# A change to a kernel

A Trainium2 kernel in raw Bass. Each change is traced through the code before it is run; then its result is given, and at the end why.

## The inputs

From the reference program:

~~~python
D_MODEL = 1024
BATCH = 1
SEQ = 512
DEPTH = 1
N_META = 16
HEAD_DIM = 64
SB_HEADS = D_MODEL // (2 * HEAD_DIM)
RW_HEADS = D_MODEL // (2 * HEAD_DIM)
SB_WIDTH = SB_HEADS * HEAD_DIM
RW_WIDTH = RW_HEADS * HEAD_DIM
DECAY_LORA = 64
AAA_LORA = 64
GATE_LORA = 128
RW_SHIFT_WIDTH = 3 * RW_WIDTH + DECAY_LORA + AAA_LORA + GATE_LORA
P_IN = 3 * SB_WIDTH + RW_SHIFT_WIDTH + 2 * D_MODEL
D_FF = -(-8 * D_MODEL // (3 * 256)) * 256
Q_BLOCK = 128
RMS_EPS = 1e-6
GN_EPS = 64e-5
kernel_name = 'hybrid_stickbreak_rwkv7_block'
_drawn_inputs = setup_inputs
def setup_inputs(seed: int = 0) -> dict:
    key = jax.random.key(seed)
    ks = jax.random.split(key, 26)
    nrm = lambda k, shape, s: jax.random.normal(k, shape, jnp.float32) * s
    L = DEPTH
    return {
        'x': nrm(ks[0], (BATCH, SEQ, D_MODEL), 1.0),
        'meta_tokens': nrm(ks[1], (N_META, D_MODEL), 1.0),
        'norm_mix_pre': 1.0 + nrm(ks[2], (L, D_MODEL), 0.05),
        'norm_mix_post': 1.0 + nrm(ks[3], (L, D_MODEL), 0.05),
        'w_in': nrm(ks[4], (L, D_MODEL, P_IN), D_MODEL ** -0.5),
        'rw_shift_mu': jax.random.uniform(ks[5], (L, RW_SHIFT_WIDTH), jnp.float32),
        'rw_decay_up': nrm(ks[6], (L, DECAY_LORA, RW_WIDTH), 0.5 * DECAY_LORA ** -0.5),
        'rw_decay_base': jax.random.uniform(ks[7], (L, RW_WIDTH), jnp.float32, -6.0, -1.0),
        'rw_aaa_up': nrm(ks[8], (L, AAA_LORA, RW_WIDTH), AAA_LORA ** -0.5),
        'rw_aaa_base': nrm(ks[9], (L, RW_WIDTH), 0.1),
        'rw_gate_up': nrm(ks[10], (L, GATE_LORA, RW_WIDTH), GATE_LORA ** -0.5),
        'rw_k_k': 0.85 + nrm(ks[11], (L, RW_WIDTH), 0.1),
        'rw_k_a': 1.0 + nrm(ks[12], (L, RW_WIDTH), 0.1),
        'rw_r_k': nrm(ks[13], (L, RW_HEADS, HEAD_DIM), 0.1),
        'rw_ln_gain': 1.0 + nrm(ks[14], (L, RW_WIDTH), 0.05),
        'rw_ln_bias': nrm(ks[15], (L, RW_WIDTH), 0.02),
        'w_branch_sb': nrm(ks[16], (L, SB_WIDTH, D_MODEL), SB_WIDTH ** -0.5),
        'w_branch_rw': nrm(ks[17], (L, RW_WIDTH, D_MODEL), RW_WIDTH ** -0.5),
        'w_out': nrm(ks[18], (L, D_MODEL, D_MODEL), D_MODEL ** -0.5),
        'norm_ffn_pre': 1.0 + nrm(ks[19], (L, D_MODEL), 0.05),
        'norm_ffn_post': 1.0 + nrm(ks[20], (L, D_MODEL), 0.05),
        'w_ffn_gate': nrm(ks[21], (L, D_MODEL, D_FF), D_MODEL ** -0.5),
        'w_ffn_up': nrm(ks[22], (L, D_MODEL, D_FF), D_MODEL ** -0.5),
        'w_ffn_down': nrm(ks[23], (L, D_FF, D_MODEL), D_FF ** -0.5),
    }
def setup_inputs(seed=0):
    import zlib
    import numpy as np
    out = dict(_drawn_inputs(seed))
    spreads = {}
    factors = {'rw_decay_up': 5.002, 'rw_aaa_base': 2.815, 'rw_ln_bias': 5.548}
    for name, (base, spread) in spreads.items():
        noise = np.random.default_rng([zlib.crc32(name.encode()), seed]).standard_normal(out[name].shape)
        drawn = base * np.exp(spread * noise) if base else spread * noise
        out[name] = __import__('jax').numpy.asarray(drawn.astype(out[name].dtype))
    for name, factor in factors.items():
        out[name] = (out[name] * factor).astype(out[name].dtype)
    return out
~~~

## The kernel

This version passes the check below. Parts that the changes do not touch are left out, as marked.

~~~python
from contextlib import ExitStack
import concourse.bass as bass
from concourse import mybir
F32 = mybir.dt.float32
F32R = mybir.dt.float32r
U8 = mybir.dt.uint8
ALU = mybir.AluOpType
ACT = mybir.ActivationFunctionType
P = 128
D = 1024
SEQ = 512
META = 16
T = META + SEQ
HALF = T // 2
KT = D // P
HD = 64
PAIRS = 4
C = 64
PAD = C - META
NC_ = 1 + SEQ // C
TP = NC_ * C
LEVELS = 6
DFF = 2816
FT = DFF // P
QB = SEQ // P
# ... lines 26 to 34 left out
K_ID, K_TRI, K_CTRI, K_BLK, K_LT, K_LE, K_IST, K_RST = 0, 128, 256, 384, 512, 576, 640, 704
NK = K_RST + T
NB = LEVELS * C
# ... lines 38 to 40 left out
ORDER = [("xwa", XWA, 0), ("xg", XG, 0)]
# ... lines 42 to 44 left out
N_IN = len(ORDER)
AHEAD = 3
MERGE = []
for _j in range(KT + AHEAD):
    if _j >= AHEAD:
        MERGE += [("branch", _j - AHEAD)]
    if _j < KT:
        MERGE += [("gate_sb", _j), ("gate_rw", _j)]
U_MIX = N_IN
U_OUT = U_MIX + 3 * KT
U_FFN = U_OUT + KT
U_DOWN = U_FFN + 2 * FT
N_UNITS = U_DOWN + FT
N_FFN_LOOP = 2 * FT // RAW
assert U_FFN % SPL == 0 and 2 * FT % RAW == 0 and RAW % SPL == 0
PREP_PE = ["decay", "aaa", "norm"]
# ... lines 61 to 74 stand in the diff
ATT_ITEMS = {**{f"Q{_j}": ([f"Q{_j}"], [f"z{_j}"], [], [f"m{_j}"] if _j < 4 else []) for _j in range(5)},
             "M": ([], [], ["min1", "min0"], []),
             "E1": ([], ["exp1"], [], []), "E0": ([], ["exp0"], [], []),
             "L1": ([], ["ln1"], ["max1"], []), "L0": ([], ["ln0"], ["max0"], []),
             "H1": ([], [], ["hi1", "lo1"], []), "H0": ([], [], ["hi0", "lo0"], []),
             **{f"C{_j}": ([f"C{_j}"], [], [f"s{_j}"], []) for _j in range(5)},
             "V1": ([], ["w1"], [], []), "V0": ([], ["w0", "wm"], [], []),
             "O": (["O"], ["o"], [], [])}
ITEMS = {"inv": INV_ITEMS, "seq": SEQ_ITEMS, "att": ATT_ITEMS}
# ... lines 84 to 92 left out
OUT_ORDER = (3, 0, 1, 2)
DOWN_ORDER = (2, 3, 0, 1)
# ... lines 95 to 103 left out
TAIL_FFN = ["silu", "act", "hi", "lo"]
TAIL_2_ACT = tail_steps([["sq_a", "sq_b", "root"]])
TAIL_2 = tail_steps([["gain_a", "mean_a", "gain_b", "rec", "res_a", "res_b"]])
FFN_AT = len(TAIL_1)
# ... lines 108 to 110 left out
def mixing_order():
    heads = 2 * PAIRS
    att = [("att", 0, f"Q{j}") for j in range(5)]
    for h in range(heads):
        for s in ("M", "E1", "O-", "E0", "L1", "L0", "H1", "Q0", "H0", "C3", "Q1", "C2", "Q2", "C1", "Q3", "V1",
                  "C0", "Q4", "C4", "V0"):
            if s == "O-":
                att += [("att", h - 1, "O")] if h else []
            elif s[0] == "Q":
                att += [("att", h + 1, s)] if h + 1 < heads else []
# ... lines 121 to 148 stand in the diff
def upto(steps, kind, n, step):
    return steps.index((kind, n, step)) + 1
def build(nc, x, meta, w_in, w_sb, w_rw, w_out, w_g, w_u, w_d, decay_up, aaa_up, gate_up,
          vecs, g_mix_pre, g_mix_post, g_ffn_pre, g_ffn_post, kf, kb, out):
    with ExitStack() as ctx:
        def sem(name):
            return ctx.enter_context(nc.semaphore(name))
# ... lines 156 to 158 left out
        def sb(name, shape, dt=F32):
            size = 1
            for n in shape[1:]:
                size *= n
            size *= 1 if dt == U8 else 4
            t = nc.alloc_sbuf_tensor_at(name, shape, dt, offset=cursor[0])
            cursor[0] += (size + 31) // 32 * 32
            assert cursor[0] <= end, (name, cursor[0], end)
            return t
# ... lines 168 to 173 left out
        bytes_ = sb("byte_masks", [P, NB], U8)
# ... lines 175 to 177 left out
        ident = consts[:, K_ID:K_ID + P]
        blk = consts[:, K_BLK:K_BLK + P]
        st_lt = consts[:, K_LT:K_LT + C]
        st_id = consts[:, K_IST:K_IST + C]
        st_le = consts[:, K_LE:K_LE + C]
# ... lines 183 to 191 left out
        qT = sb("qT", [P, PAIRS, SEQ])
        kv_at = cursor[0]
        kT = sb("kT", [P, PAIRS, T])
        vtok = sb("v_tok", [P, QB, 512])
        vmeta = sb("v_meta", [META, 512])
        ar = sb("a_r", [P, 2, PAIRS, TP])
        bk_at = cursor[0]
        bt = sb("b_t", [P, PAIRS, TP])
        kt = sb("k_t", [P, PAIRS, TP])
        vv = sb("v_t", [P, PAIRS, TP])
        sg = sb("sig_xg", [P, T])
        bonus = sb("bonus", [P, PAIRS, SEQ])
        pc = sb("p_chunk", [P, PAIRS, NC_])
# ... lines 205 to 230 left out
        cursor[0] = max(cursor[0], norm_end)
        vrow = sb("vec_rows", [NVEC, P])
        lora = sb("lora", [P, 512])
# ... lines 234 to 246 stand in the diff
        sp_ = sb("softplus", [P, NS])
        cursor[0] = sp_at
        sp_lo = sb("softplus_lo", [P, NS], F32R)
# ... lines 250 to 252 left out
        mg_hi = sb("merged_hi", [P, KT, SEQ], F32R)
        mg_lo = sb("merged_lo", [P, KT, SEQ], F32R)
        sig_t = [sb(f"sig_t{i}", [P, SEQ]) for i in range(2 * AHEAD)]
# ... lines 256 to 267 left out
        def at(offset, name, shape, dt=F32):
# ... lines 269 to 280 left out
        act_lo = sb("act_lo", [P, FT, SEQ], F32R)
        assert cursor[0] <= mix_at + 32768
        ztok2 = [at(act_at + 4096 * b, f"z_out{b}", [P, D]) for b in range(QB)]
        zsq = [sb(f"z_sq{i}", [P, 512]) for i in range(2 * QB)]
        assert cursor[0] <= act_at + (FT - HELD) * SEQ * 4
        psum = ctx.enter_context(nc.psum_tensor("psum", [P, 8, 512], F32))
        def bank(b, n=512):
            return psum[:, b, 0:n]
        def both(b):
# ... lines 290 to 295 stand in the diff
        gain_in = sem("gain_in")
        vec_in = sem("vec_in")
        const_in = sem("const_in")
# ... lines 299 to 315 left out
        in_out = sem("in_out")
# ... lines 317 to 326 left out
        mix_pe, mix_act, mix_dve, mix_pool = (sem(f"mix_{e}") for e in ("pe", "act", "dve", "pool"))
# ... lines 328 to 388 left out
        def products(u, w0, outs, xh, xl, kts, last=False):
# ... lines 390 to 392 left out
            for i, k in enumerate(kts):
                for w, xs in ((hi, xh), (hi, xl), (lo, xh)):
                    for o, (c0, c1) in outs:
                        mm = nc.tensor.matmul(o, w[:, (w0 + i) * P:(w0 + i + 1) * P], xs[:, k, c0:c1],
                                              start=(n == 0), stop=(n == total - 1))
                    n += 1
            return mm
        WIDTH = [SEQ - P * j for j in range(QB)] + [SEQ]
# ... lines 401 to 409 stand in the diff
            return slice(h * C, (h + 1) * C)
        def y_of(p):
            return ar[:, 0, p, C:TP]
        @block.sync
        def _(sp):
            sp.dma_start(xb[4][0:META, :], meta).then_inc(x_in[4], 16)
            sp.dma_start(xb[0][:], x[0:P, :]).then_inc(x_in[0], 16)
            sp.dma_start(g_row[:], g_mix_pre.to_broadcast([P, D])).then_inc(gain_in, 16)
            sp.dma_start(ident, kf[:, K_ID:K_ID + P]).then_inc(ident_in, 16)
# ... lines 419 to 423 left out
            for dst, src in ((masks_f[:], kb), (consts[:, K_TRI:NK], kf[:, K_TRI:NK]), (lora[0:64, :], decay_up),
                             (lora[64:P, :], aaa_up), (gup[:], gate_up)):
# ... lines 426 to 432 stand in the diff
                        sp.dma_start(grows[:, i, :], g.to_broadcast([P, D])).then_inc(rows_in, 16)
                    for b in OUT_ORDER:
                        sp.dma_start(resid[:, b, :], x[b * P:(b + 1) * P, :]).then_inc(resid_in, 16)
            with sp.Fori(0, N_FFN_LOOP) as i:
                for s in range(RAW):
                    sp.wait_ge(w_split, i * RAW + (U_FFN + s - RAW + 1))
# ... lines 439 to 453 left out
        def _(pool):
# ... lines 455 to 487 left out
            for t in zs:
                g.memset(t[:, OFF[4]:NS], 0.0).then_inc(mix_zero, 1)
            pool.wait_ge(mix_zero, N_ZERO)
            steps = 0
            for kind, n, item in MIXING:
                if any((kind, n, s) in MIX_POOL for s in ITEMS[kind][item][3]) and steps:
                    pool.wait_ge(mix_pool, steps)
                steps += sum((kind, n, s) in MIX_POOL for s in ITEMS[kind][item][3])
# ... lines 496 to 511 stand in the diff
                    pool.wait_ge(mix_act, upto(MIX_ACT, "att", h, f"z{j}"))
                    d = zs[h % 2][:, OFF[j]:OFF[j] + P]
                    g.affine_select(out=d, in_=d, compare_op=ALU.is_gt, fill=HIDDEN, base=0,
                                    pattern=[[1, P]], channel_multiplier=-1).then_inc(mix_pool, 1)
            pool.wait_ge(osb_h, 1)
            g.tensor_sub(osb_lo[:], qT[:], osb_hi[:].bitcast(F32)).then_inc(osb_l, 1)
            for item, r in LATE:
# ... lines 519 to 533 left out
        def _(act):
# ... lines 535 to 566 left out
            for u, (kind, f, p) in enumerate(ORDER):
# ... lines 568 to 616 left out
                if 19 <= u < 23:
                    act.wait_ge(v_tp, u - 18)
                    o = u - 19
                    s_.activation(vtok[:, :, P * o:P * o + P], quads(4, P), ACT.Copy).then_inc(v_out, 1)
                    s_.activation(vmeta[:, P * o:P * o + P], psum[0:META, 5, 0:P], ACT.Copy).then_inc(v_out, 1)
            act.wait_ge(mix_zero, N_ZERO)
# ... lines 623 to 644 stand in the diff
                    if s[0] == "Q":
# ... lines 646 to 652 stand in the diff
                        part = sp_[:, PART[int(s[1])]]
                        s_.activation(part, part, ACT.Exp).then_inc(mix_act, 1)
                    if s[0] == "L":
                        act.wait_ge(mix_act, upto(MIX_ACT, "att", h, f"exp{s[1]}"))
                        part = sp_[:, PART[int(s[1])]]
                        s_.activation(part, part, ACT.Ln, bias=1.0).then_inc(mix_act, 1)
                    if s == "V1":
                        act.wait_ge(mix_dve, upto(MIX_DVE, "att", h, "s2"))
                        w = z_h[:, OFF[2]:OFF[4]]
                        s_.activation(w, w, ACT.Exp).then_inc(mix_act, 1)
                    if s == "V0":
                        act.wait_ge(mix_dve, upto(MIX_DVE, "att", h, "s0"))
                        w = z_h[:, 0:OFF[2]]
                        s_.activation(w, w, ACT.Exp).then_inc(mix_act, 1)
                        act.wait_ge(mix_dve, upto(MIX_DVE, "att", h, "s4"))
                        w = z_h[0:META, OFF[4]:NS]
# ... lines 669 to 675 stand in the diff
                    act.wait_ge(mix_act, len(MIX_ACT))
                    act.wait_ge(mix_pool, len(MIX_POOL))
                    act.wait_ge(mix_pe, len(MIX_PE))
                    act.wait_ge(eps_ok, 2)
                    s_.activation(osb_hi[:], qT[:], ACT.Copy).then_inc(osb_h, 1)
# ... lines 681 to 779 left out
        def _(dve):
# ... lines 781 to 818 left out
            for u, (kind, f, p) in enumerate(ORDER):
# ... lines 820 to 851 left out
                if q in range(PAIRS) and step == 2:
# ... lines 853 to 863 left out
                    v_.tensor_scalar(kmod[:], a_gate[:], vcol[:, V_KA + q:V_KA + q + 1],
                                     vcol[:, NVEC + q:NVEC + q + 1], ALU.mult, ALU.add).then_inc(prep_dve, 1)
                    dve.wait_ge(prep_dve, after(PREP_DVE, q, "k_a"))
                    v_.tensor_mul(kmod[:], kmod[:], kp[q % 2][:]).then_inc(prep_dve, 1)
                    dve.wait_ge(prep_dve, after(PREP_DVE, q, "kmod"))
                    v_.scalar_tensor_tensor(rkp[:], rp[q % 2][:], vcol[:, V_RK + q:V_RK + q + 1], kmod[:],
# ... lines 870 to 907 stand in the diff
                    if h:
                        dve.wait_ge(mix_pe, upto(MIX_PE, "att", h - 1, "C4"))
                    for i in (1, 0):
                        v_.tensor_scalar(sp_[:, PART[i]], zs[h % 2][:, PART[i]], BIG_Z, None,
                                         ALU.min).then_inc(mix_dve, 1)
                if kind == "att" and s[0] == "L":
                    dve.wait_ge(mix_act, upto(MIX_ACT, "att", h, f"ln{s[1]}"))
# ... lines 915 to 922 left out
                if kind == "att" and s[0] == "C":
                    j = int(s[1])
                    rows = META if j == 4 else P
# ... lines 926 to 1049 left out
        def _(pe):
# ... lines 1051 to 1068 left out
            for u, (kind, f, p) in enumerate(ORDER):
# ... lines 1070 to 1082 left out
                if q in range(PAIRS) and step == 0:
# ... lines 1084 to 1086 left out
                    for i, (c0, c1) in enumerate(hv):
                        mm = t_.matmul(bank(4 + i, HALF), lora[0:64, q * P:q * P + P], twx[0:64, c0:c1], start=True, stop=True)
                    mm.then_inc(prep_pe, 1)
                if q - 1 in range(PAIRS) and step == 0:
                    pe.wait_ge(prep_dve, after(PREP_DVE, q - 1, "rk"))
                    for i, (c0, c1) in enumerate(hv):
                        mm = t_.matmul(bank(6 + i, HALF), blk, rkp[:, c0:c1], start=True, stop=True)
                    mm.then_inc(bonus_pe, 1)
                if q in range(PAIRS) and step == 1:
# ... lines 1096 to 1098 left out
                    for i, (c0, c1) in enumerate(hv):
                        mm = t_.matmul(bank(6 + i, HALF), lora[64:P, q * P:q * P + P], twx[64:P, c0:c1], start=True, stop=True)
                    mm.then_inc(prep_pe, 1)
                    pe.wait_ge(prep_act, after(PREP_ACT, q, "ksq"))
                    for i, (c0, c1) in enumerate(hv):
                        mm = t_.matmul(bank(4 + i, HALF), blk, ksq[:, c0:c1], start=True, stop=True)
                    mm.then_inc(prep_pe, 1)
                if 19 <= u < 23:
# ... lines 1107 to 1112 left out
                    for b4 in range(QB):
                        t_.transpose(quads(4, P)[:, b4, :], vst[o % 2][:, META + P * b4:META + P * b4 + P], ident)
                    t_.transpose(psum[0:META, 5, 0:P], vst[o % 2][:, 0:META], ident).then_inc(v_tp, 1)
            pe.wait_ge(in_out, N_IN - 1)
            pe.wait_ge(v_out, 2 * PAIRS)
            pe.wait_ge(prep_dve, PAIRS * len(PREP_DVE))
# ... lines 1119 to 1211 stand in the diff
                        if j == 3:
                            pe.wait_ge(mix_dve, upto(MIX_DVE, "att", h, "lo1"))
                        else:
                            i = 0 if j == 4 else j + 1
                            pe.wait_ge(mix_dve, upto(MIX_DVE, "att", h, f"s{i}"))
                            for part in (sp_hi, sp_lo):
                                t_.matmul(psum[:, CBANK, SEQ - WIDTH[i]:SEQ], tri_r[:, P:2 * P],
                                          part[:, OFF[i]:OFF[i] + WIDTH[i]], start=False, stop=False,
                                          skip_group_check=True)
                        for part in (sp_hi, sp_lo):
                            mm = t_.matmul(psum[0:kn, CBANK, SEQ - WIDTH[j]:SEQ], tri_r[0:kn, 0:kn],
                                           part[0:kn, OFF[j]:OFF[j] + WIDTH[j]], start=(j == 3 and part is sp_hi),
# ... lines 1224 to 1231 stand in the diff
                        for j in range(QB):
                            mm = t_.matmul(ps[:, SEQ - WIDTH[j]:SEQ], vtok[:, j, vc], z_h[:, OFF[j]:OFF[j] + WIDTH[j]],
                                           start=False, stop=(j == QB - 1))
                        mm.then_inc(mix_pe, 1)
            for kind, i in LATE:
                if kind == "osb":
                    pe.wait_ge(mix_act, len(MIX_ACT))
                    pe.wait_ge(mix_dve, len(MIX_DVE))
# ... lines 1240 to 1322 left out
            early, late = DOWN_ORDER[:2], DOWN_ORDER[2:]
            turns = [(k, b) for bs in (early, late) for k in range(2) for b in bs] + \
                    [(k, b) for k in range(2, FT - HELD) for b in DOWN_ORDER]
            for k, b in turns:
# ... lines 1327 to 1329 left out
                mm = block_products(U_DOWN + k, k, b, act_hi, act_lo, range(2), FT)
                if b == DOWN_ORDER[-1]:
                    mm.then_inc(w_used, 1)
            for b in DOWN_ORDER:
                for h in range(2):
                    for k in range(FT - HELD, FT):
                        if b == DOWN_ORDER[0] and h == 0:
                            pe.wait_ge(w_split, U_DOWN + k + 1)
                        mm = block_products(U_DOWN + k, k, b, act_hi, act_lo, (h,), FT)
                    mm.then_inc(blocks_done, 1)
def tables():
    import numpy as np
    i = np.arange(P)
    row, col = i[:, None], i[None, :]
# ... lines 1344 to 1350 left out
    f[:, K_LE:K_LE + C] = s <= t
    f[:, K_IST:K_IST + C] = s == t
# ... lines 1353 to 1359 stand in the diff
    import concourse.bacc as bacc
    from concourse.bass_utils import run_bass_kernel_spmd
# ... lines 1362 to 1380 left out
~~~

## The check

Each version is built for the chip and then run in the instruction-level simulator with its race detector on. The run must end, and the outputs must be finite and agree with the reference within bounds. A version can fail by a data race, a semaphore race, a deadlock, NaN or inf, wrong values, a read of memory that it has not written, or a refusal by the build. The simulator fills memory that was never written with NaN and refuses most reads of bytes that still belong to an earlier tile.

## Change 1, to the kernel above

~~~diff
--- before.py
+++ after.py
@@ -61,14 +61,13 @@
 PREP_ACT = ["sig", "ksq", "aaa", "inc", "inv", "exc", "rnorm"]
 PREP_DVE = ["csum", "max", "recip", "kkn", "a", "bneg", "b", "k_a", "kmod", "rk"]
 PREP_POOL = ["csum_x", "kk", "chunk", "r", "k"]
-INV_ITEMS = {"A": (["A"], [], ["aab", "xt0", "arb"], ["ixt"]),
-             **{f"W{_j}": ([f"W{_j}"], [f"w{_j}"], [], []) for _j in range(1, LEVELS)},
-             **{f"Y{_j}": ([f"Y{_j}"], [], [f"xt{_j}"], []) for _j in range(1, LEVELS)},
-             **{f"R{_j}": ([f"R{_j}"], [f"x{_j}"], [], []) for _j in range(LEVELS - 1)}}
-SEQ_ITEMS = {"B": ([], [], [], ["bh"]),
-             "F": (["F", "T0"], ["bh"], ["aak", "ark"], []),
-             "K": ([], [], [], ["kh"]),
-             "T": (["T1", "T2"], ["kh"], ["v"], []),
+BATCHES = [tuple(range(c, min(c + 2, NC_))) for c in range(0, NC_, 2)]
+INV_ITEMS = {"A": (["A", "L"], [], ["x0", "aab"], ["ident"]),
+             **{f"W{_j}": ([f"W{_j}", f"R{_j - 1}"], [f"w{_j}", f"xt{_j - 1}"], [], []) for _j in range(1, LEVELS)},
+             **{f"Y{_j}": ([f"Y{_j}"], [], [f"x{_j}"], []) for _j in range(1, LEVELS)}}
+SEQ_ITEMS = {"F": (["F", "RB"], [], ["aak", "ark", "arb"], []),
+             "B": ([], [], [], ["bh", "kh"]),
+             "T": (["T0", "T1", "T2"], ["bh", "kh"], ["v"], []),
              "Z": (["Z"], ["z"], [], []),
              "SA": (["SA"], ["sa"], ["decay"], []),
              "S": (["OUT", "S"], ["out"], ["s"], [])}
@@ -121,28 +120,30 @@
             else:
                 att += [("att", h, s)]
     att += [("att", heads - 1, "O")]
-    inverse = ["A", "R0"] + [f"{s}{j}" for j in range(1, LEVELS) for s in ("W", "Y", "R")][:-1]
-    half = len(inverse) // 2
-    rounds = half * (NC_ - 1) + len(inverse) + 2
+    inverse = ["A"] + [f"{s}{j}" for j in range(1, LEVELS) for s in ("W", "Y")]
+    n = len(inverse)
+    lines = {}
+    for b, chunks in enumerate(BATCHES):
+        for k, item in enumerate(inverse):
+            lines.setdefault(n * b + k, []).append(("inv", b, item))
+        for e, c in enumerate(chunks):
+            for at, item in ((-3, "F"), (-3, "B"), (-2, "T"), (-1, "Z"), (0, "SA"), (1, "S")):
+                lines.setdefault(n * (b + 1) + 5 * e + at, []).append(("seq", c, item))
+    rounds = max(lines) + 1
     order = []
     taken = 0
     for r in range(rounds):
-        seq = []
-        for c in range(NC_):
-            for at, item in ((-7, "B"), (-6, "F"), (-6, "K"), (-4, "T"), (-3, "Z"), (0, "SA"), (1, "S")):
-                if r == half * c + len(inverse) + at:
-                    seq.append(("seq", c, item))
-        lots = [[("inv", c, inverse[r - half * c]) for c in range(e, NC_, 2) if 0 <= r - half * c < len(inverse)]
-                for e in range(2)] + [seq]
+        lots = lines[r] + [None]
         for i, lot in enumerate(lots):
-            order += lot
-            upto = (3 * r + i + 1) * len(att) // (3 * rounds)
-            order += att[taken:upto]
-            taken = upto
+            order += [lot] if lot else []
+            upto = (len(lots) * r + i + 1) * len(att) // (len(lots) * rounds)
+            order += att[taken:max(taken, upto)]
+            taken = max(taken, upto)
     return order
 MIXING = mixing_order()
 LAST_C = NC_ - 1
 LEFT_OUT = [("seq", LAST_C, s) for s in ("T0", "T1", "S", "bh", "kh", "decay", "s")]
+LEFT_OUT += [("inv", b, s) for b in range(len(BATCHES)) for s in (f"R{LEVELS - 1}",)]
 MIX_PE, MIX_ACT, MIX_DVE, MIX_POOL = (
     [(kind, n, step) for kind, n, item in MIXING for step in ITEMS[kind][item][e] if (kind, n, step) not in LEFT_OUT]
     for e in range(4))
@@ -234,13 +235,12 @@
         cursor[0] = mix_at
         def st(name):
             return sb(name, [P, PAIRS, C])
-        xt = [st(f"xt{i}") for i in range(3)]
-        arb = [st(f"arb{i}") for i in range(3)]
-        xx = [st(f"x{i}") for i in range(2)]
-        ww = [st(f"w{i}") for i in range(2)]
-        aab = [st(f"aab{i}") for i in range(2)]
-        aak, ark, bh, kh, v_tm, z_st, sa_st, s_st = (
-            st(n) for n in ("aak", "ark", "bh", "kh", "v_tm", "z_st", "sa_st", "s_st"))
+        def batch(name):
+            return sb(name, [P, 2, 4, C])
+        xt = [batch(f"xt{i}") for i in range(2)]
+        aab, xx, ww = (batch(n) for n in ("aab", "x_inv", "w_inv"))
+        arb, aak, ark, bh, kh, v_tm, z_st, sa_st, s_st = (
+            st(n) for n in ("arb", "aak", "ark", "bh", "kh", "v_tm", "z_st", "sa_st", "s_st"))
         NS = 1280 + SEQ
         zs = [sb(f"scores{i}", [P, NS]) for i in range(2)]
         sp_at = cursor[0]
@@ -290,6 +290,10 @@
             return psum[:, b:b + 2, 0:HALF]
         def halves(ap):
             return ap.rearrange("p (a b) -> p a b", a=2)
+        def sides(b, c0, m, n=C, n0=0, n1=C):
+            return psum[:, b:b + 2, c0:c0 + m * n].rearrange("p b (m n) -> p b m n", n=n)[:, :, :, n0:n1]
+        def by_side(ap):
+            return ap.rearrange("p (b q) n -> p b q n", b=2)
         def quads(b, n):
             return psum[:, b, 0:PAIRS * n].rearrange("p (q n) -> p q n", q=PAIRS)
         ident_in = sem("ident_in")
@@ -401,9 +405,8 @@
         OFF = [sum(WIDTH[:j]) for j in range(QB + 1)]
         KEYS = [(META + P * j, P) for j in range(QB)] + [(0, META)]
         PART = (slice(0, NS // 2), slice(NS // 2, NS))
-        I0, I1 = (0, 2), (1, 3)
-        S0, S1 = 4, 5
-        CBANK, QBANK = 6, 7
+        IB, SB_ = 0, 2
+        CBANK, QBANKS = 4, (5, 6)
         def cols(c):
             return slice(c * C, (c + 1) * C)
         def head(h):
@@ -426,7 +429,7 @@
                 sp.dma_start(dst, src).then_inc(const_in, 16)
             for u in range(2, U_FFN):
                 load_unit(sp, u)
-                if u == U_FFN - 3:
+                if u == U_FFN - 1:
                     sp.wait_ge(w_used, U_OUT)
                     sp.wait_ge(mrg_dve, 4 * KT)
                     for i, g in enumerate((g_mix_post, g_ffn_pre, g_ffn_post)):
@@ -496,16 +499,14 @@
                 c = h = n
                 e = c % 2
                 if (kind, item) == ("inv", "A"):
-                    if c >= 3:
-                        pool.wait_ge(mix_pe, upto(MIX_PE, "seq", c - 3, "SA"))
-                    g.tensor_copy(xt[c % 3][:], st_id.unsqueeze(1).to_broadcast([P, PAIRS, C])).then_inc(mix_pool, 1)
+                    if n:
+                        pool.wait_ge(mix_pe, upto(MIX_PE, "inv", n - 1, f"R{LEVELS - 2}"))
+                    g.tensor_copy(xx[:].rearrange("p b m n -> p (b m) n"),
+                                  st_id.unsqueeze(1).to_broadcast([P, 8, C])).then_inc(mix_pool, 1)
                 if (kind, item) == ("seq", "B") and c != LAST_C:
-                    pool.wait_ge(mix_pe, upto(MIX_PE, "inv", c, "A"))
+                    pool.wait_ge(mix_pe, upto(MIX_PE, "seq", c, "RB"))
                     pcb = pc[:, :, c:c + 1].to_broadcast([P, PAIRS, C])
                     g.tensor_tensor(bt[:, :, cols(c)], bt[:, :, cols(c)], pcb, ALU.mult).then_inc(mix_pool, 1)
-                if (kind, item) == ("seq", "K") and c != LAST_C:
-                    pool.wait_ge(mix_pe, upto(MIX_PE, "seq", c, "F"))
-                    pcb = pc[:, :, c:c + 1].to_broadcast([P, PAIRS, C])
                     g.tensor_tensor(kt[:, :, cols(c)], kt[:, :, cols(c)], pcb, ALU.mult).then_inc(mix_pool, 1)
                 if kind == "att" and item[0] == "Q" and item != "Q4":
                     j = int(item[1])
@@ -623,22 +624,25 @@
             for kind, n, s in MIXING:
                 c = h = n
                 e = c % 2
-                if kind == "inv" and s[0] in "RW":
-                    act.wait_ge(mix_pe, upto(MIX_PE, "inv", c, s))
-                    dst, bnk = (xx[e], I1[e]) if s[0] == "R" else (ww[e], I0[e])
-                    s_.activation(dst[:], quads(bnk, C), ACT.Copy).then_inc(mix_act, 1)
-                if kind == "seq":
-                    for name, it, bnk, dst in (("T0", "F", S1, bh), ("T1", "T", S0, kh)):
-                        if s == it and c != LAST_C:
-                            act.wait_ge(mix_pe, upto(MIX_PE, "seq", c, name))
-                            s_.activation(dst[:], quads(bnk, C), ACT.Copy).then_inc(mix_act, 1)
-                    for name, bnk, dst in (("Z", S0, z_st), ("SA", S1, sa_st)):
-                        if s == name:
-                            act.wait_ge(mix_pe, upto(MIX_PE, "seq", c, name))
-                            s_.activation(dst[:], quads(bnk, C), ACT.Copy).then_inc(mix_act, 1)
-                    if s == "S":
-                        act.wait_ge(mix_pe, upto(MIX_PE, "seq", c, "OUT"))
-                        s_.activation(ar[:, 0, :, cols(c)], quads(S0, C), ACT.Copy).then_inc(mix_act, 1)
+                if kind == "inv" and s[0] == "W":
+                    j = int(s[1])
+                    m = 2 * len(BATCHES[n])
+                    act.wait_ge(mix_pe, upto(MIX_PE, "inv", n, f"R{j - 1}"))
+                    s_.activation(ww[:, :, 0:m, :], sides(IB, 0, m), ACT.Copy).then_inc(mix_act, 1)
+                    s_.activation(xt[n % 2][:, :, 0:m, :], sides(IB, 256, m), ACT.Copy).then_inc(mix_act, 1)
+                if kind == "seq" and s == "T" and c != LAST_C:
+                    act.wait_ge(mix_pe, upto(MIX_PE, "seq", c, "T2"))
+                    s_.activation(by_side(bh[:]), sides(SB_, 0, 2), ACT.Copy).then_inc(mix_act, 1)
+                    s_.activation(by_side(kh[:]), sides(SB_, 128, 2), ACT.Copy).then_inc(mix_act, 1)
+                if kind == "seq" and s == "Z":
+                    act.wait_ge(mix_pe, upto(MIX_PE, "seq", c, "Z"))
+                    s_.activation(by_side(z_st[:]), sides(SB_, 0, 2), ACT.Copy).then_inc(mix_act, 1)
+                if kind == "seq" and s == "SA":
+                    act.wait_ge(mix_pe, upto(MIX_PE, "seq", c, "SA"))
+                    s_.activation(by_side(sa_st[:]), sides(SB_, 0, 2), ACT.Copy).then_inc(mix_act, 1)
+                if kind == "seq" and s == "S":
+                    act.wait_ge(mix_pe, upto(MIX_PE, "seq", c, "OUT" if c == LAST_C else "S"))
+                    s_.activation(by_side(ar[:, 0, :, cols(c)]), sides(SB_, 0, 2), ACT.Copy).then_inc(mix_act, 1)
                 if kind == "att":
                     hp, hr = h // 2, h % 2
                     z_h = zs[h % 2]
@@ -646,7 +650,7 @@
                         j = int(s[1])
                         rows = META if j == 4 else P
                         act.wait_ge(mix_pe, upto(MIX_PE, "att", h, s))
-                        s_.activation(z_h[0:rows, OFF[j]:OFF[j] + WIDTH[j]], psum[0:rows, QBANK, 0:WIDTH[j]],
+                        s_.activation(z_h[0:rows, OFF[j]:OFF[j] + WIDTH[j]], psum[0:rows, QBANKS[j % 2], 0:WIDTH[j]],
                                       ACT.Copy).then_inc(mix_act, 1)
                     if s[0] == "E":
                         act.wait_ge(mix_dve, upto(MIX_DVE, "att", h, f"min{s[1]}"))
@@ -669,7 +673,7 @@
                         s_.activation(w, w, ACT.Exp).then_inc(mix_act, 1)
                     if s == "O":
                         act.wait_ge(mix_pe, upto(MIX_PE, "att", h, "O"))
-                        s_.activation(qT[hr * HD:(hr + 1) * HD, hp, :], psum[hr * HD:(hr + 1) * HD, QBANK, :],
+                        s_.activation(qT[hr * HD:(hr + 1) * HD, hp, :], psum[hr * HD:(hr + 1) * HD, QBANKS[1], :],
                                       ACT.Copy).then_inc(mix_act, 1)
             for kind, i in LATE:
                 if kind == "osb":
@@ -870,38 +874,42 @@
                                             ALU.mult, ALU.mult).then_inc(prep_dve, 1)
             dve.wait_ge(mix_zero, N_ZERO)
             v_.tensor_copy(tri_r[:], consts[:, K_TRI:K_TRI + 2 * P]).then_inc(tri_ok, 1)
-            def pairs_of(ap):
-                return ap.unsqueeze(1).to_broadcast([P, PAIRS, ap.shape[1]])
+            def sides_of(ap, m):
+                return ap.unsqueeze(1).unsqueeze(1).to_broadcast([P, 2, m, ap.shape[1]])
             for kind, n, s in MIXING:
                 c = h = n
                 e = c % 2
                 if kind == "inv" and s == "A":
-                    dve.wait_ge(mix_pe, upto(MIX_PE, "inv", c, "A"))
-                    ab, rb = quads(I0[e], P)[:, :, 0:C], quads(I0[e], P)[:, :, C:P]
-                    v_.tensor_tensor(aab[e][:], ab, pairs_of(st_lt), ALU.mult).then_inc(mix_dve, 1)
-                    dve.wait_ge(mix_pool, upto(MIX_POOL, "inv", c, "ixt"))
-                    v_.copy_predicated(xt[c % 3][:], pairs_of(bytes_[:, 0:C]), ab).then_inc(mix_dve, 1)
-                    v_.tensor_tensor(arb[c % 3][:], rb, pairs_of(st_le), ALU.mult).then_inc(mix_dve, 1)
+                    m = 2 * len(BATCHES[n])
+                    dve.wait_ge(mix_pe, upto(MIX_PE, "inv", n, "L"))
+                    dve.wait_ge(mix_pool, upto(MIX_POOL, "inv", n, "ident"))
+                    v_.copy_predicated(xx[:, :, 0:m, :], sides_of(bytes_[:, 0:C], m), sides(IB, 256, m)).then_inc(mix_dve, 1)
+                    v_.tensor_tensor(aab[:, :, 0:m, :], sides(IB, 0, m), sides_of(st_lt, m), ALU.mult).then_inc(mix_dve, 1)
                 if kind == "inv" and s[0] == "Y":
-                    dve.wait_ge(mix_pe, upto(MIX_PE, "inv", c, s))
-                    m = int(s[1]) * C
-                    v_.copy_predicated(xt[c % 3][:], pairs_of(bytes_[:, m:m + C]), quads(I1[e], C)).then_inc(mix_dve, 1)
+                    m = 2 * len(BATCHES[n])
+                    dve.wait_ge(mix_pe, upto(MIX_PE, "inv", n, s))
+                    c0 = int(s[1]) * C
+                    dst = xt[n % 2] if s == f"Y{LEVELS - 1}" else xx
+                    v_.copy_predicated(dst[:, :, 0:m, :], sides_of(bytes_[:, c0:c0 + C], m), sides(IB, 0, m)).then_inc(mix_dve, 1)
                 if kind == "seq" and s == "F":
-                    dve.wait_ge(mix_pe, upto(MIX_PE, "seq", c, "F"))
-                    ak, rk = quads(S0, P)[:, :, 0:C], quads(S0, P)[:, :, C:P]
-                    v_.tensor_tensor(aak[:], ak, pairs_of(st_lt), ALU.mult).then_inc(mix_dve, 1)
-                    v_.tensor_tensor(ark[:], rk, pairs_of(st_le), ALU.mult).then_inc(mix_dve, 1)
+                    dve.wait_ge(mix_pe, upto(MIX_PE, "seq", c, "RB"))
+                    ak, rk = sides(SB_, 0, 2, P), sides(SB_, 0, 2, P, C, P)
+                    v_.tensor_tensor(by_side(aak[:]), ak, sides_of(st_lt, 2), ALU.mult).then_inc(mix_dve, 1)
+                    v_.tensor_tensor(by_side(ark[:]), rk, sides_of(st_le, 2), ALU.mult).then_inc(mix_dve, 1)
+                    v_.tensor_tensor(by_side(arb[:]), sides(SB_, 256, 2), sides_of(st_le, 2), ALU.mult).then_inc(mix_dve, 1)
                 if kind == "seq" and s == "T":
                     dve.wait_ge(mix_pe, upto(MIX_PE, "seq", c, "T2"))
-                    v_.tensor_copy(v_tm[:], quads(S1, C)).then_inc(mix_dve, 1)
+                    if c != LAST_C:
+                        dve.wait_ge(mix_act, upto(MIX_ACT, "seq", c, "kh"))
+                    v_.tensor_copy(by_side(v_tm[:]), sides(SB_, 256, 2)).then_inc(mix_dve, 1)
                 if kind == "seq" and s == "SA" and c != LAST_C:
                     dve.wait_ge(mix_pe, upto(MIX_PE, "seq", c, "SA"))
                     pcb = pc[:, :, c:c + 1].to_broadcast([P, PAIRS, C])
                     v_.tensor_tensor(z_st[:], s_st[:], pcb, ALU.mult).then_inc(mix_dve, 1)
                 if kind == "seq" and s == "S" and c != LAST_C:
-                    dve.wait_ge(mix_pe, upto(MIX_PE, "seq", c, "S"))
+                    dve.wait_ge(mix_act, upto(MIX_ACT, "seq", c, "out"))
                     dve.wait_ge(mix_dve, upto(MIX_DVE, "seq", c, "decay"))
-                    v_.tensor_tensor(s_st[:], quads(S1, C), z_st[:], ALU.add).then_inc(mix_dve, 1)
+                    v_.tensor_tensor(by_side(s_st[:]), sides(SB_, 128, 2), by_side(z_st[:]), ALU.add).then_inc(mix_dve, 1)
                 if kind == "att" and s == "M":
                     dve.wait_ge(mix_act, upto(MIX_ACT, "att", h, "z4"))
                     dve.wait_ge(mix_pool, upto(MIX_POOL, "att", h, "m3"))
@@ -1119,93 +1127,122 @@
             pe.wait_ge(bonus_dve, PAIRS)
             pe.wait_ge(mix_zero, N_ZERO)
             pe.wait_ge(w_split, U_MIX + 1)
-            def heads(outs, terms):
-                for p in range(PAIRS):
-                    for i, (w, m) in enumerate(terms):
-                        for hd in (head(0), head(1)):
-                            mm = t_.matmul(outs[hd, p, :], w(hd, p), m(hd, p), start=(i == 0), stop=(i == len(terms) - 1))
+            def rows(p, hd, moved):
+                return head(hd ^ (p // 2 & moved))
+            def heads(bnk, c0, n, moved, terms):
+                def one(p, i, first, last):
+                    at, w, m = terms[i]
+                    o0 = c0 + p % 2 * n
+                    for hd in range(2):
+                        k = rows(p, hd, at)
+                        mm = t_.matmul(psum[rows(p, hd, moved), bnk + p // 2, o0:o0 + n], w(k, p), m(k, p),
+                                       start=first, stop=last, skip_group_check=True)
+                    return mm
+                own = [i for i, t in enumerate(terms) if t[0] == moved]
+                across = [i for i, t in enumerate(terms) if t[0] != moved]
+                mixed = len(own) > 0 and len(across) > 0
+                if mixed:
+                    for p in (2, 3):
+                        for i in own:
+                            one(p, i, p == 2 and i == own[0], False)
+                rest = across or own
+                for q in range(2):
+                    for i in range(len(terms)):
+                        mm = one(q, i, q == 0 and i == 0, i == len(terms) - 1)
+                        if i < len(rest):
+                            mm = one(2 + q, rest[i], not mixed and q == 0 and i == 0, i == len(rest) - 1)
                 return mm
             def whole(t):
-                return lambda hd, p: t[hd, p, :]
-            def identity(hd, p):
-                return st_id[hd, :]
+                return lambda k, p: t[k, p, :]
+            def identity(k, p):
+                return st_id[k, :]
+            def of_batch(t, e):
+                return lambda k, p: t[k, p // 2, 2 * e + p % 2, :]
             LAST = LEVELS - 1
             pe.wait_ge(tri_ok, 1)
             for kind, n, s in MIXING:
                 c = h = n
-                e = c % 2
-                at_c = lambda t: lambda hd, p: t[hd, p, cols(c)]
-                a_and_r = lambda hd, p: ar[hd, :, p, cols(c)]
+                if kind == "inv":
+                    chunks = BATCHES[n]
+                    x_t = xt[n % 2]
                 if kind == "inv" and s == "A":
-                    if c == 1:
-                        pe.wait_ge(in_out, N_IN)
-                    if c >= 2:
-                        pe.wait_ge(mix_act, upto(MIX_ACT, "inv", c - 2, f"w{LAST}"))
-                    heads(quads(I0[e], P), [(at_c(bt), a_and_r)]).then_inc(mix_pe, 1)
-                if kind == "inv" and s[0] == "R":
-                    pe.wait_ge(mix_dve, upto(MIX_DVE, "inv", c, f"xt{s[1]}"))
-                    heads(quads(I1[e], C), [(whole(xt[c % 3]), identity)]).then_inc(mix_pe, 1)
+                    if n:
+                        pe.wait_ge(mix_dve, upto(MIX_DVE, "inv", n - 1, f"x{LAST}"))
+                    for e, c in enumerate(chunks):
+                        mm = heads(IB, 2 * C * e, C, 1, [(0, lambda k, p: bt[k, p, cols(c)], lambda k, p: ar[k, 0, p, cols(c)])])
+                    mm.then_inc(mix_pe, 1)
+                    for e, c in enumerate(chunks):
+                        mm = heads(IB, 256 + 2 * C * e, C, 1, [(0, lambda k, p: ar[k, 0, p, cols(c)], lambda k, p: bt[k, p, cols(c)])])
+                    mm.then_inc(mix_pe, 1)
                 if kind == "inv" and s[0] == "W":
                     j = int(s[1])
-                    pe.wait_ge(mix_act, upto(MIX_ACT, "inv", c, f"x{j - 1}"))
-                    if j == 1:
-                        pe.wait_ge(mix_dve, upto(MIX_DVE, "inv", c, "arb"))
-                    heads(quads(I0[e], C), [(whole(aab[e]), whole(xx[e]))]).then_inc(mix_pe, 1)
+                    pe.wait_ge(mix_dve, upto(MIX_DVE, "inv", n, "aab" if j == 1 else f"x{j - 1}"))
+                    for e in range(len(chunks)):
+                        mm = heads(IB, 2 * C * e, C, 0, [(1, of_batch(aab, e), of_batch(xx, e))])
+                    mm.then_inc(mix_pe, 1)
+                    for e in range(len(chunks)):
+                        mm = heads(IB, 256 + 2 * C * e, C, 0, [(1, of_batch(xx, e), identity)])
+                    mm.then_inc(mix_pe, 1)
                 if kind == "inv" and s[0] == "Y":
-                    pe.wait_ge(mix_act, upto(MIX_ACT, "inv", c, f"w{s[1]}"))
-                    heads(quads(I1[e], C), [(whole(ww[e]), whole(xt[c % 3]))]).then_inc(mix_pe, 1)
+                    pe.wait_ge(mix_act, upto(MIX_ACT, "inv", n, f"xt{int(s[1]) - 1}"))
+                    for e in range(len(chunks)):
+                        if s == f"Y{LAST}":
+                            mm = heads(IB, 2 * C * e, C, 0, [(0, of_batch(ww, e), of_batch(x_t, e))])
+                        else:
+                            mm = heads(IB, 2 * C * e, C, 1, [(0, of_batch(x_t, e), of_batch(ww, e))])
+                    mm.then_inc(mix_pe, 1)
                 if kind == "seq" and s == "F":
-                    if c:
+                    if c == 0:
+                        pe.wait_ge(in_out, N_IN)
+                    else:
                         pe.wait_ge(mix_act, upto(MIX_ACT, "seq", c - 1, "out"))
-                    heads(quads(S0, P), [(at_c(kt), a_and_r)]).then_inc(mix_pe, 1)
-                    if c != LAST_C:
-                        pe.wait_ge(mix_pool, upto(MIX_POOL, "seq", c, "bh"))
-                        if c:
-                            pe.wait_ge(mix_dve, upto(MIX_DVE, "seq", c - 1, "s"))
-                        heads(quads(S1, C), [(at_c(bt), identity)]).then_inc(mix_pe, 1)
+                        pe.wait_ge(mix_dve, upto(MIX_DVE, "seq", c - 1, "s"))
+                    heads(SB_, 0, P, 1, [(0, lambda k, p: kt[k, p, cols(c)], lambda k, p: ar[k, :, p, cols(c)])]).then_inc(mix_pe, 1)
+                    heads(SB_, 256, C, 1, [(0, lambda k, p: bt[k, p, cols(c)], lambda k, p: ar[k, 1, p, cols(c)])]).then_inc(mix_pe, 1)
                 if kind == "seq" and s == "T":
-                    pe.wait_ge(mix_dve, upto(MIX_DVE, "seq", c, "ark"))
+                    pe.wait_ge(mix_dve, upto(MIX_DVE, "seq", c, "arb"))
                     if c != LAST_C:
                         pe.wait_ge(mix_pool, upto(MIX_POOL, "seq", c, "kh"))
-                        heads(quads(S0, C), [(at_c(kt), identity)]).then_inc(mix_pe, 1)
-                        pe.wait_ge(mix_act, upto(MIX_ACT, "seq", c, "bh"))
-                    elif c:
-                        pe.wait_ge(mix_dve, upto(MIX_DVE, "seq", c - 1, "s"))
-                    heads(quads(S1, C), [(at_c(vv), identity)]).then_inc(mix_pe, 1)
+                        heads(SB_, 0, C, 1, [(0, lambda k, p: bt[k, p, cols(c)], identity)]).then_inc(mix_pe, 1)
+                        heads(SB_, 128, C, 1, [(0, lambda k, p: kt[k, p, cols(c)], identity)]).then_inc(mix_pe, 1)
+                    heads(SB_, 256, C, 1, [(0, lambda k, p: vv[k, p, cols(c)], identity)]).then_inc(mix_pe, 1)
                 if kind == "seq" and s == "Z":
-                    if c != LAST_C:
-                        pe.wait_ge(mix_act, upto(MIX_ACT, "seq", c, "kh"))
                     pe.wait_ge(mix_dve, upto(MIX_DVE, "seq", c, "v"))
-                    a_c = lambda hd, p: ar[hd, 0, p, cols(c)]
-                    heads(quads(S0, C), [(a_c, whole(s_st)), (whole(aak), whole(v_tm))][0 if c else 1:]).then_inc(mix_pe, 1)
+                    a_c = lambda k, p: ar[k, 0, p, cols(c)]
+                    heads(SB_, 0, C, 0, [(0, a_c, whole(s_st)), (1, whole(aak), whole(v_tm))][0 if c else 1:]).then_inc(mix_pe, 1)
                 if kind == "seq" and s == "SA":
+                    b, e = divmod(c, 2)
                     pe.wait_ge(mix_act, upto(MIX_ACT, "seq", c, "z"))
-                    pe.wait_ge(mix_dve, upto(MIX_DVE, "inv", c, f"xt{LAST}"))
-                    heads(quads(S1, C), [(whole(xt[c % 3]), whole(z_st))]).then_inc(mix_pe, 1)
+                    pe.wait_ge(mix_dve, upto(MIX_DVE, "inv", b, f"x{LAST}"))
+                    heads(SB_, 0, C, 1, [(0, of_batch(xt[b % 2], e), whole(z_st))]).then_inc(mix_pe, 1)
                     if c == LAST_C:
                         products(U_MIX, 0, [(bank(0), (META, T))], h_hi, h_lo, range(KT)).then_inc(w_used, 1)
                 if kind == "seq" and s == "S":
                     pe.wait_ge(mix_act, upto(MIX_ACT, "seq", c, "sa"))
-                    r_c = lambda hd, p: ar[hd, 1, p, cols(c)]
-                    heads(quads(S0, C), [(whole(s_st), r_c), (whole(v_tm), whole(ark)),
-                                         (whole(sa_st), whole(arb[c % 3]))][0 if c else 1:]).then_inc(mix_pe, 1)
+                    r_c = lambda k, p: ar[k, 1, p, cols(c)]
+                    heads(SB_, 0, C, 0, [(0, whole(s_st), r_c), (1, whole(v_tm), whole(ark)),
+                                         (1, whole(sa_st), whole(arb))][0 if c else 1:]).then_inc(mix_pe, 1)
                     if c == LAST_C:
                         continue
-                    heads(quads(S1, C), [(whole(bh), whole(sa_st)), (whole(kh), whole(v_tm))]).then_inc(mix_pe, 1)
+                    heads(SB_, 128, C, 0, [(1, whole(bh), whole(sa_st)), (1, whole(kh), whole(v_tm))]).then_inc(mix_pe, 1)
                 if kind == "att":
                     hp, hr = h // 2, h % 2
-                    rows = slice(hr * HD, (hr + 1) * HD)
+                    lanes = slice(hr * HD, (hr + 1) * HD)
                     if s[0] == "Q":
                         j = int(s[1])
                         k0, kn = KEYS[j]
-                        if j:
-                            pe.wait_ge(mix_act, upto(MIX_ACT, "att", h, f"z{j - 1}"))
-                        elif h >= 2:
-                            pe.wait_ge(mix_act, upto(MIX_ACT, "att", h - 2, "o"))
-                        elif h:
-                            pe.wait_ge(mix_act, upto(MIX_ACT, "att", 0, "z4"))
-                        t_.matmul(psum[0:kn, QBANK, 0:WIDTH[j]], kT[rows, hp, k0:k0 + kn],
-                                  qT[rows, hp, SEQ - WIDTH[j]:SEQ], start=True, stop=True).then_inc(mix_pe, 1)
+                        if j >= 2:
+                            pe.wait_ge(mix_act, upto(MIX_ACT, "att", h, f"z{j - 2}"))
+                        elif h and j == 0:
+                            pe.wait_ge(mix_act, upto(MIX_ACT, "att", h - 1, "z4"))
+                        elif h and j == 1:
+                            pe.wait_ge(mix_act, upto(MIX_ACT, "att", h - 1, "z3"))
+                            if h >= 2:
+                                pe.wait_ge(mix_act, upto(MIX_ACT, "att", h - 2, "o"))
+                        if h == 2 * PAIRS - 2 and j == 0:
+                            pe.wait_ge(in_out, N_IN)
+                        t_.matmul(psum[0:kn, QBANKS[j % 2], 0:WIDTH[j]], kT[lanes, hp, k0:k0 + kn],
+                                  qT[lanes, hp, SEQ - WIDTH[j]:SEQ], start=True, stop=True).then_inc(mix_pe, 1)
                     if s[0] == "C":
                         j = int(s[1])
                         kn = KEYS[j][1]
@@ -1224,8 +1261,9 @@
                                            stop=(j == 4 and part is sp_lo), skip_group_check=True)
                         mm.then_inc(mix_pe, 1)
                     if s == "O":
-                        ps = psum[rows, QBANK, :]
+                        ps = psum[lanes, QBANKS[1], :]
                         z_h = zs[h % 2]
+                        pe.wait_ge(mix_act, upto(MIX_ACT, "att", min(h + 1, 2 * PAIRS - 1), "z3"))
                         pe.wait_ge(mix_act, upto(MIX_ACT, "att", h, "wm"))
                         vc = slice(h * HD, (h + 1) * HD)
                         t_.matmul(ps, vmeta[:, vc], z_h[0:META, OFF[4]:NS], start=True, stop=False)
@@ -1353,7 +1391,8 @@
     f[:, K_RST:K_RST + T] = (np.arange(T)[None, :] + PAD) % C != 0
     b = np.zeros((P, NB), np.float32)
     for j in range(LEVELS):
-        b[:, j * C:(j + 1) * C] = (t >> (j + 1) == s >> (j + 1)) & (t >> j & 1 == 1) & (s >> j & 1 == 0)
+        late, early = (t, s) if j == LEVELS - 1 else (s, t)
+        b[:, j * C:(j + 1) * C] = (late >> (j + 1) == early >> (j + 1)) & (late >> j & 1 == 1) & (early >> j & 1 == 0)
     return f, b
 def kernel(**inputs):
     import numpy as np
~~~

### Trace

1. Hunks in order.
- `BATCHES`, `INV_ITEMS`, `SEQ_ITEMS`: new step names. Inversion runs on chunk pairs (0,1),(2,3),(4,5),(6,7),(8).
- `mixing_order`: one item per line slot, and a new `LEFT_OUT` entry.
- SBUF: `xt` x2, `aab`, `xx`, `ww` become [P,2,4,C]; `arb` becomes single.
- SBUF and PSUM views: `sides` is a view over two banks; `by_side` splits the pairs of an SBUF tensor to match it.
- Banks: `IB`=0,1; `SB_`=2,3; `CBANK`=4; `QBANKS`=5,6.
- SP: the gain and residual loads move behind the last two `load_unit` calls.
- Pool: identity goes into `xx`; `bt` and `kt` are scaled in one item.
- ACT, DVE, PE: rewritten inversion and sequence steps, new Q/O waits, and `heads` with crossed rows.
- Table: masks are transposed except at the last level.

2. Schedule. `inverse` has 11 items. Batch b occupies lines 11b to 11b+10. Chunk c has SA at 11(b+1)+5e. Chunk 0: F,B at 8, T 9, Z 10, SA 11, S 12. Chunk 1: 13 to 17. Chunk 2: 19 to 23. Chunk 8: 52 to 56. Is a line missing, giving a KeyError? Inversion fills 0..54, 55 holds SA and 56 holds S, so `lines[r]` exists for all 57. Line 10 puts Y5 before Z; line 11 puts SA 0 before A of batch 1. `R5` in `LEFT_OUT` matches no step, since W items name only R0..R4.

3. Do emitted increments match the lists? W on PE: W then R. On ACT: w then xt. A on DVE: x0 then aab. F on PE: F, RB; on DVE: aak, ark, arb. T on PE: T0, T1, T2 with the first two skipped at chunk 8. B on Pool: bh, kh, skipped at 8. S: OUT, then S skipped at 8. All agree.

4. Algebra and layout. `A` uses `bt` stationary, giving rows s, columns t. `L` swaps them, giving rows t. `xx` is therefore untransposed, and the new mask with `late`=s (the row) fits it. W gives aab^T·x. Y1..Y4 give xt^T·ww = xAx in `xx` layout. Y5 gives ww^T·xt, the transpose, into `xt` with the old-orientation mask. SA uses `xt` stationary, giving x·z. Rows: `aab` and `xx` are moved (1). W/R read at 1 and write 0, so `ww` and `xt` are 0. Y reads 0 and writes 1, matching `xx`; Y5 writes 0, matching `xt`. Z reads `ar`,`s_st` at 0 and `aak`,`v_tm` at 1, as F and T wrote them. `sa_st`, `arb`, `ark`, `bh`, `kh` are all 1; `s_st`, `z_st` and out are 0. Every term agrees with its writer.

5. Start flags. `first` is set once per bank for both halves hd. The Trainium skill's PSUM page says such a start clears the bits of the whole bank on written quadrants, so p=1 (or 3) without start overwrites. In the mixed case, p=2 with own[0] starts bank 3, p=3 overwrites, and the across terms add. With `terms` of three (OUT), own=[0], rest=[1,2]; p=2,3 receive 0 then 1 then 2. With chunk 0, Z has one across term and OUT two, not mixed, and start falls at q=0,i=0. The later start at column 128, 256 or 384 touches bits only, and the earlier group is complete.

6. Row tiles. The same page warns about different row tiles writing one bank × quadrant together. In banks 2 and 3 unmixed calls keep one mapping per bank: bank 2 straight, bank 3 crossed. In mixed Z and OUT, bank 3 takes own (straight) then across (crossed) with no semaphore. Between them stand the two p=0 matmuls, on both row tiles. The p=0 matmul on row tile 0 queues behind own p=3 on that tile, and matmuls start and finish in program order. Whether that spacing always suffices, the Trainium skill does not say. This remains a risk, not a shown fault.

7. IB hazards. DVE finishes A with aab, and W1 waits `"aab"`. W_j (j>1) waits x{j-1}, which follows its bank read. ACT waits R{j-1}, so it never reads while R writes. Y_j waits xt{j-1}, the second ACT read. A of the next batch waits x5. Pool's next identity waits R4, the final reader of `xx`. `xt[n%2]` is rewritten at line 11n+1; its last SA reader was at 11(n-1)+5, earlier on PE, and ACT waits a later PE step. `ww` is rewritten after R{j-1}, which follows Y{j-1}.

8. SB_ hazards. T waits arb, so F's data is read. DVE `v` waits kh on ACT, so the two engines do not meet in a bank. At chunk 8 ACT has no T reads. Z waits v; SA waits z; S waits sa; out waits S; s waits out. Next F waits out and s. The read of `z_st` by s precedes ACT's next z through F's wait. `bt` scaling waits RB, which follows both F and the pair's A/L. Chunk 1's bt is read by A at line 0 and scaled at 13. No race appears.

9. The wait on `in_out` N_IN formerly stood at c=1, whose banks were 2 and 3. F of chunk 0 now carries it, and SB_ is 2,3. For attention it is repeated at h=6, j=0. Before F of chunk 0, about 8/57 of attention runs, heads 0 and 1. What the last unit writes is left out; the guard fits pair 3.

10. Q/O banks. Q0(h) in bank 5 waits z4(h-1); Q1(h) waits z3(h-1) and o(h-2); Q2,Q3,Q4 wait z0,z1,z2. O(h) in bank 6 waits z3(h+1), emitted in section h, before "O-". Does Q0's dropped wait on o(h-2) let z0(h) overwrite `zs` under O(h-2)? O(h-2) stands before Q0(h) on PE, matmuls complete in order, and ACT waits Q0(h). Closed. The last O takes index 7, already emitted.

11. End of mixing. The final line places S of chunk 8 before roughly the last two attention items, V0 and O. O waits wm, which follows ACT's out, so banks 2,3 are drained before later gates. `products` in bank 0 comes after x5 of batch 4. O now sits in bank 6 rather than 7; the later gate banks are left out.

12. Operands. `sides` has three free dimensions (2, m, C), the three-pattern form the skill's DVE page names for tensor_tensor. One PSUM input each. Pool touches SBUF only. Space: 20 KiB before, 10+9 KiB now.

13. SP. Loads of the last two w_out units now precede the w_used wait. They need raw slots only as far as the printed code shows, and the out products need those units before any gain row. No cycle is visible.

14. Weighing: no certain fault was found. The riskiest new access is bank 3 in the mixed `heads`, straight row tile then crossed; in-order matmuls with `one(q, i, ...)` between them close it as far as the code shows. Hidden gate banks are second. The forecast is a pass.

Verdict before the run: it passes the check (chance of passing: 77 in 100).

### Result

The version failed with a data race.

~~~text
PsumBankConflict: PSUM bank conflict (core 0): PE WRITE(psum) and the earlier PE WRITE(psum) both use PSUM bank 3, partitions 0-31, and nothing orders them: the earlier instruction is PE instruction #1812 and engine PE is only synchronized with PE instructions through #1772. PSUM collision: two Tensor Engine matmuls from different row tiles (stationary operands at SBUF partitions 0 and 64, tiling mode 64x64) write the same PSUM bank quadrant (partitions 0-63 and 0-63) without ordering. The PE array runs different row tiles of one tiling mode concurrently; on trn2 this is NRT error 1004 (PSUM_COLLISION) at 4 or more fp32 columns per matmul and silently wrong sums at 1-2 columns.
Prior Instruction I-4773 :  PE Matmult out=[dt.float32@psum_set+1600:[[4096, 64], [1, 64]]] in=[dt.float32@s_st_134_set+192:[[256, 64], [1, 64]], dt.float32@a_r_76_set+1792:[[4608, 64], [1, 64]]] start_tensor_calc=False stop_tensor_calc=False tile_size=(64, 64) tile_position=(0, 0) 
Current Instruction I-4777 :  PE Matmult out=[dt.float32@psum_set+1536:[[4096, 64], [1, 64]]] in=[dt.float32@v_tm_131_set+16512:[[256, 64], [1, 64]], dt.float32@aak_127_set+16512:[[256, 64], [1, 64]]] start_tensor_calc=False stop_tensor_calc=True tile_size=(64, 64) tile_position=(64, 0) 
~~~

## Trying a fix

Step 6 found the spot: in mixed `heads`, I-4773 is p=3's own term on tile_position (0, 0) and I-4777 is p=2's across term on (64, 0), both in bank 3. Program order is no guard. A completion wait inside `heads` can repair it and serves both Z and OUT.

~~~diff
--- before.py
+++ after.py
@@ -330,4 +330,5 @@
         mix_zero = sem("mix_zero")
         mix_pe, mix_act, mix_dve, mix_pool = (sem(f"mix_{e}") for e in ("pe", "act", "dve", "pool"))
+        own_pe = sem("own_pe")
         post_pe, post_act, post_dve, post_pool = (sem(f"post_{e}") for e in ("pe", "act", "dve", "pool"))
         osb_h = sem("osb_h")
@@ -1130,4 +1131,5 @@
             def rows(p, hd, moved):
                 return head(hd ^ (p // 2 & moved))
+            own_groups = [0]
             def heads(bnk, c0, n, moved, terms):
                 def one(p, i, first, last):
@@ -1145,5 +1147,7 @@
                     for p in (2, 3):
                         for i in own:
-                            one(p, i, p == 2 and i == own[0], False)
+                            mm = one(p, i, p == 2 and i == own[0], False)
+                    mm.then_inc(own_pe, 1)
+                    own_groups[0] += 1
                 rest = across or own
                 for q in range(2):
@@ -1151,4 +1155,6 @@
                         mm = one(q, i, q == 0 and i == 0, i == len(terms) - 1)
                         if i < len(rest):
+                            if mixed and q == 0 and i == 0:
+                                pe.wait_ge(own_pe, own_groups[0])
                             mm = one(2 + q, rest[i], not mixed and q == 0 and i == 0, i == len(rest) - 1)
                 return mm
~~~

The last own matmul raises `own_pe`, and PE waits for that count before the first across matmul in bank 3, so the two row tiles never overlap there. Z and OUT of chunks 1 to 8 give 16 increments, each ordered after the previous wait. The other `heads` calls change row tile only after waits on evacuation. The remaining risk is a later fault that this one hid, likeliest in the left-out gate banks beside O's bank 6. Chance of passing: 80 in 100.

The patched version passed the check.

The run confirms that the wait on `own_pe` ends the reported conflict and that no other fault in the check hid behind it; the patched version was not run on a chip. The patch cures the fault: the own matmuls complete before another row tile writes bank 3. It gives up the overlap of own terms with every matmul behind the wait, bank 2's later ones included. Z and OUT share the lines, so no second place needs mending.

## Why change 1 failed

The deciding rule is the chip's and stands on the Trainium skill's PSUM page: software must order different row tiles of one tiling mode that write one bank quadrant. Before the change `heads` used one `hd` for operands and output, so each row tile kept its own quadrants. An increment on the last own matmul fires on its completion, and matmuls complete in order. Whether this spaced pair overlaps on a chip was not tested.

The trace in hindsight. Step 6 reached the place and dropped it. It saw "own (straight) then across (crossed) with no semaphore", then leaned on two p=0 matmuls and "matmuls start and finish in program order". In-order start and finish do not stop two row tiles from running together. Asking whether the spacing suffices was the wrong test, since the page that step 6 cites leaves this ordering to software.

Step 8 closed its list of `SB_` hazards with "No race appears", which was false too: bank 3 is one of the `SB_` banks, and the list weighed waits between engines but not the two row tiles of one PE call. Step 14 then called in-order matmuls the closing line and forecast a pass.

The printed code was enough: `terms` of Z and OUT has `at` 0 and 1 with `moved` 0, and no wait stands inside the failing `heads`. Step 6's point about OUT was right, and the patched version's wait serves it as well. The hidden gate banks in steps 11 and 14 produced no reported fault. Step 11's rough count is one short: by `upto`, three attention items follow S of chunk 8, namely C4, V0 and O. Its argument through `wm` still holds.

To carry over. When a change crosses operand and output halves on the tensor engine, list row tile, bank and output quadrant for each matmul; where two row tiles of one tiling mode write one bank quadrant, the later write needs a wait, direct or through another engine, or an explicit drain, that orders it after the earlier one's completion. Intervening matmuls or program order do not supply it.
